# Two FFN layers with S5 and gMLP mixers and layer norms

A Trainium2 kernel in Tile, and a series of changes to it. Each change is traced through the code, then its result is given.

The kernel runs six sublayers over 256 rows: gated FFNs around an S5 mixer and a gMLP mixer, each closed by a residual layer norm. `Stream` loads weight blocks into three `raw` slots on `nc.sync`, and ScalarE and VectorE, with GpSimd for some pieces, split each into float32r `hi` and `lo` parts held in five slots, so that three matmuls give a product of nearly fp32 precision in PSUM. `ffn` computes hidden chunk c with `chunk_in`, then multiplies chunk c - 2 into four accumulators with `step_out`, and `close` finishes the last three blocks and the norm. The S5 tables are prepared in small pieces that `Stream.tick` calls as background work during the first FFN. Instructions are written inside `tc.manual_schedule()`; the framework places the semaphore waits from the tile accesses, and a tile's first write waits for a free slot of its tag.

## The inputs

The reference program's inputs, by name, type and shape:

~~~text
x: float32 [1, 256, 1024]
ln_g: float32 [2, 3, 1024]
ln_b: float32 [2, 3, 1024]
ffn_w_in: float32 [2, 2, 1024, 5632]
ffn_w_out: float32 [2, 2, 2816, 1024]
s5_w_in: float32 [1, 1024, 1024]
s5_a_re: float32 [1, 64, 64]
s5_a_im: float32 [1, 64, 64]
s5_log_dt: float32 [1, 64]
s5_b_re: float32 [1, 64, 64, 16]
s5_b_im: float32 [1, 64, 64, 16]
s5_c_re: float32 [1, 64, 16, 64]
s5_c_im: float32 [1, 64, 16, 64]
s5_d: float32 [1, 1024]
s5_w_glu: float32 [1, 1024, 1024]
s5_b_glu: float32 [1, 1024]
s5_w_out: float32 [1, 1024, 1024]
g_w_in: float32 [1, 1024, 2048]
g_b_in: float32 [1, 2048]
g_ln_g: float32 [1, 1024]
g_ln_b: float32 [1, 1024]
g_w_s: float32 [1, 8, 128, 128]
g_b_s: float32 [1, 8, 128]
g_w_out: float32 [1, 1024, 1024]
~~~

## The kernel

This version passes the check below. Parts that the changes do not touch are left out, as marked.

~~~python
import math
from contextlib import ExitStack
import concourse.bass as bass
import concourse.tile as tile
from concourse import mybir
from concourse.masks import make_identity
from concourse._compat import with_exitstack
F32 = mybir.dt.float32
F32R = mybir.dt.float32r
I32 = mybir.dt.int32
AF = mybir.ActivationFunctionType
ALU = mybir.AluOpType
PSUM = bass.MemoryType.PSUM
P = 128
D = 1024
KD = D // P
SEQ = 256
DFF = 2816
FC = 256
NCH = DFF // FC
ALPHA = math.sqrt(2.0)
EPS = 1e-5
HEADS = 8
PAIRS = 32
CT = 8
T = 4
NS = SEQ // T
TWO_PI = (6.28125, 0.0019350051879882812, 3.019916050561733e-07)
LN2 = (0.693359375, -2.12194440e-4)
ROUND = 1.5 * 2.0 ** 23
SUB = 2048
SUBS = (("ffn", 0, 0), ("s5", 0, 1), ("ffn", 0, 2), ("ffn", 1, 0), ("gmlp", 1, 1), ("ffn", 1, 2))
N_SPLIT = 5
N_RAW = 3
N_Q = 6
PREP_US = 1.4
class Stream:
    def __init__(self, nc, raw_pool, split_pool):
        self.nc, self.raw_pool, self.split_pool = nc, raw_pool, split_pool
        self.specs, self.raws, self.parts = [], {}, {}
        self.n_loaded = self.n_split = self.n_done = 0
        self.background = []
        self.limit = None
        self.early = lambda: None
    def add(self, *parts):
        self.specs.append(parts)
        return len(self.specs) - 1
    def load(self):
        i = self.n_loaded
        raw = self.raw_pool.tile([P, SUB], F32, tag="raw", name=f"raw{i}")
        for dst, src in self.specs[i]:
            self.nc.sync.dma_start(out=dst(raw), in_=src)
        self.raws[i] = raw
        self.n_loaded += 1
    def next_block(self):
        i = self.n_split
        if i == self.n_loaded:
            self.load()
        raw = self.raws.pop(i)
        hi = self.split_pool.tile([P, SUB], F32R, tag="hi", name=f"hi{i}")
        lo = self.split_pool.tile([P, SUB], F32R, tag="lo", name=f"lo{i}")
        self.parts[i] = (hi, lo)
        self.n_split += 1
        return raw, hi, lo
    def split(self, pieces=1, eng=None):
        nc = self.nc
        eng = eng or [nc.vector]
        raw, hi, lo = self.next_block()
        w = SUB // pieces
        for p in range(pieces):
            s = slice(p * w, (p + 1) * w)
            nc.scalar.copy(hi[:, s], raw[:, s])
            eng[p % len(eng)].tensor_tensor(lo[:, s], raw[:, s], hi[:, s].bitcast(F32), op=ALU.subtract)
    def split_pieces(self, n):
        nc = self.nc
        raw, hi, lo = self.next_block()
        def piece(p):
            s = slice(p * SUB // n, (p + 1) * SUB // n)
            nc.scalar.copy(hi[:, s], raw[:, s])
            nc.vector.tensor_tensor(lo[:, s], raw[:, s], hi[:, s].bitcast(F32), op=ALU.subtract)
        return piece
    def split_slowly(self):
        nc = self.nc
        raw, hi, lo = self.next_block()
        nc.scalar.copy(hi, raw)
        def rest(p):
            s = slice(p, p + SUB // 2)
            nc.vector.tensor_tensor(lo[:, s], raw[:, s], hi[:, s].bitcast(F32), op=ALU.subtract)
            if p and self.n_loaded < len(self.specs):
                self.load()
        return [lambda p=p: rest(p) for p in (0, SUB // 2)]
    def fill(self):
        end = len(self.specs) if self.limit is None else self.limit
        while self.n_loaded < end and self.n_loaded - self.n_split < N_RAW:
            self.load()
    def tick(self, n=1, pieces=1, eng=None):
        while n and self.n_split < len(self.specs) and self.n_split - self.n_done < N_SPLIT:
            self.split(pieces, eng)
            self.fill()
            n -= 1
        if self.background:
            self.background.pop(0)()
    def get(self, i):
        while self.n_split <= i:
            assert self.n_split - self.n_done < N_SPLIT
            self.tick()
        return self.parts[i]
    def done(self, i):
        self.parts.pop(i)
        self.n_done += 1
@with_exitstack
def hybrid(ctx: ExitStack, tc: tile.TileContext, a: dict, out: bass.AP, subs=SUBS):
    nc = tc.nc
    pool = lambda name, bufs, **kw: ctx.enter_context(tc.tile_pool(name=name, bufs=bufs, **kw))
    const = pool("const", 1)
    raw_p = pool("raw", N_RAW)
    split_p = pool("split", N_SPLIT)
    xt_p = pool("xt", 1)
    g_p = pool("g", 2)
    gt_p = pool("gt", 7)
    ln_p = pool("ln", 1)
    st_p = pool("st", 2)
    mm_p = pool("mm", 4, space=PSUM)
    acc_p = pool("acc", 4, space=PSUM)
    ident = const.tile([P, P], F32, name="ident")
    make_identity(nc, ident)
    zero = const.tile([P, P], F32R, name="zero")
    nc.gpsimd.memset(zero.bitcast(F32), 0.0)
    mhalf = const.tile([P, 1], F32, name="mhalf")
    nc.gpsimd.memset(mhalf, -0.5)
    h = [const.tile([P, D], F32, name=f"h{t}") for t in range(2)]
    xt = xt_p.tile([P, 2, 2, KD, P], F32R, name="xt")
    xth, xtl = ([xt[:, t, j] for t in range(2)] for j in range(2))
    ws = Stream(nc, raw_p, split_p)
    def transpose_split(src, hi, lo, n, perm=False):
        ps = mm_p.tile([P, 512], F32, tag="mm", name="tps")
# ... lines 137 to 143 left out
        nc.vector.tensor_tensor(lo, v, hi.bitcast(F32), op=ALU.subtract)
    def make_xt(t, perm=False, parts=range(2)):
        for g in parts:
            s = slice(4 * g, 4 * g + 4)
            transpose_split(h[t][:, 512 * g:512 * g + 512], xth[t][:, s], xtl[t][:, s], 4, perm)
    def mm3(ps, xh, xl, wh, wl, start, stop):
        nc.tensor.matmul(ps, xh, wh, start=start, stop=False)
        nc.tensor.matmul(ps, xh, wl, start=False, stop=False)
        nc.tensor.matmul(ps, xl, wh, start=False, stop=stop)
    def mm3t(ps, wh, wl, k, start, stop):
        xh, xl = (xt[:, :, j, k] for j in range(2))
        nc.tensor.matmul(ps, wh, xh, start=start, stop=False)
        nc.tensor.matmul(ps, wh, xl, start=False, stop=False)
        nc.tensor.matmul(ps, wl, xh, start=False, stop=stop)
    def load_ln(li, si, eng):
        g = ln_p.tile([P, D], F32, tag="gam", name="gam")
        b = ln_p.tile([P, D], F32, tag="bet", name="bet")
        eng.dma_start(out=g, in_=a["ln_g"][li, si:si + 1, :].broadcast_to([P, D]))
        eng.dma_start(out=b, in_=a["ln_b"][li, si:si + 1, :].broadcast_to([P, D]))
        return g, b
    def rstd_of(mv, eps):
        rstd = st_p.tile([P, 2], F32, tag="rstd", name="rstd")
        nc.gpsimd.tensor_scalar(rstd[:, 0:1], mv[:, 1:2], eps, 1.0, op0=ALU.add, op1=ALU.mult)
        nc.gpsimd.tensor_tensor(rstd[:, 1:2], rstd[:, 0:1], mhalf, op=ALU.pow)
        return rstd[:, 1:2]
    def normalize(dst, src, mv, rstd, g, b):
        for n in range(2):
            s = slice(512 * n, 512 * n + 512)
            nc.vector.scalar_tensor_tensor(src[:, s], in0=src[:, s], scalar=mv[:, 0:1], in1=g[:, s], op0=ALU.subtract, op1=ALU.mult)
        for n in range(2):
            s = slice(512 * n, 512 * n + 512)
            nc.vector.scalar_tensor_tensor(dst[:, s], in0=src[:, s], scalar=rstd, in1=b[:, s], op0=ALU.mult, op1=ALU.add)
    def layernorm(t, acc, gb, hscale, eps):
        r = ln_p.tile([P, D], F32, tag="r", name="r", bufs=2)
        st = st_p.tile([P, 2, 6], F32, tag="bst", name="bst")
        for n in range(2):
            s = slice(512 * n, 512 * n + 512)
            nc.vector.scalar_tensor_tensor(r[:, s], in0=h[t][:, s], scalar=hscale, in1=acc[n], op0=ALU.mult, op1=ALU.add)
            nc.vector.bn_stats(st[:, n], r[:, s])
        mv = st_p.tile([P, 2], F32, tag="mv", name="mv")
        nc.vector.bn_aggr(mv, st)
        normalize(h[t], r, mv, rstd_of(mv, eps), *gb)
    def add_cols(w, col, width):
        ids = []
        for kh in range(2):
            src = w[512 * kh:512 * kh + 512, col:col + width].rearrange("(k p) n -> p k n", p=P)
            ids.append(ws.add((lambda raw: raw.rearrange("p (k n) -> p k n", k=4), src)))
        return ids
    def add_rows(w, row):
        src = w[row:row + 256, :].rearrange("(k p) n -> p k n", p=P)
        return ws.add((lambda raw: raw.rearrange("p (k n) -> p k n", k=2), src))
    def in_mm(ids, t, ps, ks):
        for k in ks:
            wh, wl = ws.get(ids[k // 4])
            s = slice(512 * (k % 4), 512 * (k % 4) + 512)
            mm3(ps, xth[t][:, k], xtl[t][:, k], wh[:, s], wl[:, s], k == 0, k == KD - 1)
    def done(ids):
        for i in ids:
            ws.done(i)
    def new_acc():
        return [acc_p.tile([P, 512], F32, tag="acc", name="acc") for _ in range(2)]
    def close(li, si, acc, blocks, mm, gb, hscale, eps, last):
        for t in range(2):
            for j, b in enumerate(blocks):
                for n, kt in [(0, 0), (0, 1), (1, 0), (1, 1)]:
                    mm(j, t, n, kt, acc[t][n])
                    if (t, j, n, kt) == (1, len(blocks) - 1, 0, 0) and not last:
                        make_xt(0, next_kind[li, si] == "s5")
                if t == 1:
                    ws.done(b)
                    if j == 0:
                        ws.tick(1, 2, [nc.gpsimd, nc.vector])
                elif j < len(blocks) - 1:
                    ws.tick()
            if t == 1 and not last:
                ws.tick(1, 2, [nc.gpsimd, nc.vector])
            layernorm(t, acc[t], gb, hscale, eps)
            if last:
                for n in range(2):
                    s = slice(512 * n, 512 * n + 512)
                    (nc.sync, nc.scalar)[n].dma_start(out=out[0, P * t:P * t + P, s], in_=h[t][:, s])
    def plan_ffn(li, fi, fine):
        w_in, w_out = a["ffn_w_in"][li, fi], a["ffn_w_out"][li, fi]
        ids = {"in": {}, "out": {}}
        def add_in(c):
            ids["in"][c] = []
            for kh in range(2):
                parts = []
                step = 1 if fine and c == 0 else 4
                for k in range(0, 4, step):
                    row = 512 * kh + P * k
                    src = w_in[row:row + P * step, :].rearrange("(k p) (g n) -> p k g n", p=P, g=2)[:, :, :, c * FC:c * FC + FC]
                    dst = lambda raw, k=k, step=step: raw.rearrange("p (k g n) -> p k g n", k=4, g=2)[:, k:k + step]
                    if step == 1:
                        parts.append((lambda raw, dst=dst: dst(raw)[:, 0], src[:, 0]))
# ... lines 239 to 252 left out
    def ffn(ids, li, si, first, last):
# ... lines 254 to 256 left out
        def new_gt(c, m):
            if (c, m) not in gts:
                gts[c, m] = gt_p.tile([P, 2, SEQ], F32R, tag="gt", name="gt")
            return gts[c, m]
        def finish_g():
            while pend:
                c, t, g = pend.pop(0)
                ps = mm_p.tile([P, 2, P], F32, tag="mm", name="tps")
                for m in range(2):
                    nc.tensor.transpose(ps[:, m], g[:, m * P:(m + 1) * P], ident)
                for m in range(2):
                    hi, lo = (new_gt(c, m)[:, j, P * t:P * t + P] for j in range(2))
                    nc.scalar.copy(hi, ps[:, m])
                    nc.vector.tensor_tensor(lo, ps[:, m], hi.bitcast(F32), op=ALU.subtract)
        def in_act(c, t, ps):
            sgg = g_p.tile([P, 2, FC], F32, tag="sgg", name="sgg")
            sg, g = sgg[:, 0], sgg[:, 1]
            nc.scalar.activation(sg, ps[:, :FC], AF.Silu)
            nc.vector.tensor_tensor(g, ps[:, FC:], sg, op=ALU.mult)
            pend.append((c, t, g))
        def step_in(c, t):
            ps = mm_p.tile([P, 512], F32, tag="mm", name="ips")
            in_mm(ids["in"][c], t, ps, range(4))
            if t:
                finish_g()
            ws.tick()
            in_mm(ids["in"][c], t, ps, range(4, KD))
            in_act(c, t, ps)
            if t == 1:
                done(ids["in"][c])
            ws.tick()
        def chunk_in(c):
            for m in range(2):
                ps = mm_p.tile([P, 2, SEQ], F32, tag="mm", name="ips")
                for g in range(2):
                    for k in range(KD):
                        wh, wl = ws.get(ids["in"][c][k // 4])
                        s = slice(512 * (k % 4) + FC * g + P * m, 512 * (k % 4) + FC * g + P * m + P)
                        mm3t(ps[:, g], wh[:, s], wl[:, s], k, k == 0, k == KD - 1)
                    if (m, g) == (1, 1):
                        done(ids["in"][c])
                    if g:
                        act_t(c, m, ps)
                    if (m, g) == (0, 1):
                        finish_g()
                    ws.tick()
        def act_t(c, m, ps):
            sgg = g_p.tile([P, 2, SEQ], F32, tag="sgg", name="sgg")
            sg, g = sgg[:, 0], sgg[:, 1]
            x = new_gt(c, m)
            nc.scalar.activation(sg, ps[:, 0], AF.Silu)
            nc.vector.tensor_tensor(g, ps[:, 1], sg, op=ALU.mult)
            nc.scalar.copy(x[:, 0], g)
            nc.vector.tensor_tensor(x[:, 1], g, x[:, 0].bitcast(F32), op=ALU.subtract)
        def start_in():
            ps = [mm_p.tile([P, 512], F32, tag="mm", name="ips") for _ in range(2)]
            mm = lambda t, k: in_mm(ids["in"][0], t, ps[t], [k])
            make_xt(0, parts=[0])
            split = ws.split_pieces(4)
            split(0)
            make_xt(0, parts=[1])
            mm(0, 0)
            split(1)
            make_xt(1)
            mm(0, 1)
            for k in range(2):
                mm(1, k)
            for k in range(2, 4):
                split(k)
                for t in range(2):
                    mm(t, k)
            ws.early()
            split = ws.split_pieces(4)
            for k in range(4):
                split(k)
                for t in range(2):
                    mm(t, 4 + k)
                if k >= 2:
                    ws.tick(0)
            ws.fill()
            ws.tick(2)
            for t in range(2):
                in_act(0, t, ps[t])
            done(ids["in"][0])
        def mm_out(c, t, n, kt, ps):
            gh, gl = (gts[c, kt][:, j, P * t:P * t + P] for j in range(2))
            wh, wl = ws.get(ids["out"][c])
            s = slice(D * kt + 512 * n, D * kt + 512 * n + 512)
            mm3(ps, gh, gl, wh[:, s], wl[:, s], c == 0 and kt == 0, c == NCH - 1 and kt == 1)
        def step_out(c, t):
            if c == 0:
                acc[t] = new_acc()
            for kt in range(2):
                for n in range(2):
                    mm_out(c, t, n, kt, acc[t][n])
            if t == 1:
                ws.done(ids["out"][c])
            ws.tick()
        if first:
            start_in()
            chunk_in(1)
        else:
            step_in(0, 0)
            step_in(1, 0)
            make_xt(1)
            step_in(0, 1)
            step_in(1, 1)
        for c in range(2, NCH):
            chunk_in(c)
            if c == NCH - 1:
                gb = load_ln(li, si, nc.gpsimd)
            if c < NCH - 1:
                step_out(c - 2, 0)
                step_out(c - 2, 1)
        c0 = NCH - 3
        close(li, si, acc, [ids["out"][c] for c in range(c0, NCH)], lambda j, t, n, kt, ps: mm_out(c0 + j, t, n, kt, ps),
              gb, 2 * ALPHA, 4 * EPS, last)
    def close_mixer(ids, li, si, operand, gb, hscale, eps, last):
        def mm(j, t, n, kt, ps):
            wh, wl = ws.get(ids[j])
            k = 2 * j + kt
            s = slice(D * kt + 512 * n, D * kt + 512 * n + 512)
            mm3(ps, *operand(k, t), wh[:, s], wl[:, s], k == 0, k == KD - 1)
        acc = [new_acc(), new_acc()]
        for t in range(2):
            for n, kt in [(0, 0), (0, 1), (1, 0), (1, 1)]:
                mm(0, t, n, kt, acc[t][n])
        ws.done(ids[0])
        ws.tick()
        close(li, si, acc, ids[1:], lambda j, *args: mm(j + 1, *args), gb, hscale, eps, last)
    def plan_gmlp():
        cols = [add_cols(a["g_w_in"][0], c, 512) for c in (1024, 1536, 0, 512)]
        return cols, [add_rows(a["g_w_out"][0], 256 * b) for b in range(4)]
    def load_gmlp(pool):
        row = lambda ap: ap.broadcast_to([P, ap.shape[-1]])
        b_v = pool.tile([P, D], F32, name="b_v")
        nc.gpsimd.dma_start(out=b_v, in_=row(a["g_b_in"][0:1, D:2 * D]))
        vg = pool.tile([P, D], F32, name="vg")
        nc.gpsimd.dma_start(out=vg, in_=row(a["g_ln_g"][0:1, :]))
        vb = pool.tile([P, D], F32, name="vb")
        nc.gpsimd.dma_start(out=vb, in_=row(a["g_ln_b"][0:1, :]))
        b_u = load_column(pool, a["g_b_in"][0, 0:D], "b_u")
        b_s = pool.tile([P, HEADS, P], F32, name="b_s")
        nc.gpsimd.dma_start(out=b_s.rearrange("p h i -> p (h i)"), in_=row(a["g_b_s"].rearrange("o h i -> o (h i)")))
        w_s = pool.tile([P, HEADS, P], F32, name="w_s")
        nc.gpsimd.dma_start(out=w_s, in_=a["g_w_s"][0].rearrange("h i j -> i h j"))
        w_st = pool.tile([P, HEADS, P], F32, name="w_st")
        return b_v, vg, vb, b_u, b_s, w_s, w_st
    def prepare_gmlp(par):
        w_s, w_st = par[5:]
        for q in range(2):
            ps = mm_p.tile([P, 512], F32, tag="mm", name="wps")
            for j in range(4):
                nc.tensor.transpose(ps[:, j * P:(j + 1) * P], w_s[:, 4 * q + j], ident)
            nc.scalar.copy(w_st[:, 4 * q:4 * q + 4], ps.rearrange("p (h i) -> p h i", h=4))
        nc.gpsimd.memset(w_st[64:128, :, 0:64], 0.0)
    def gmlp(plan, par, pool, li, si, first, last):
        cols, rows = plan
        b_v, vg, vb, b_u, b_s, _, w_st = par
        v = [pool.tile([P, D], F32, name=f"v{t}") for t in range(2)]
        u = [pool.tile([P, SEQ], F32, name=f"u{h}") for h in range(HEADS)]
        def step_v(c, t):
            ps = mm_p.tile([P, 512], F32, tag="mm", name="zps")
            in_mm(cols[c], t, ps, range(4))
            ws.tick()
            in_mm(cols[c], t, ps, range(4, KD))
            if t == 1:
                done(cols[c])
            ws.tick()
            return c, t, ps
        def act_v(c, t, ps):
            z = v[t][:, 512 * c:512 * c + 512]
            nc.vector.tensor_tensor(z, ps, b_v[:, 512 * c:512 * c + 512], op=ALU.add)
            nc.scalar.activation(z, z, AF.Gelu_apprx_tanh)
        def step_u(hd):
            ids = cols[2 + hd // 4]
            ps = mm_p.tile([P, SEQ], F32, tag="mm", name="zps")
# ... lines 434 to 441 left out
        def norm_v(t):
            st = st_p.tile([P, 2, 6], F32, tag="bst", name="bst")
            for n in range(2):
                nc.vector.bn_stats(st[:, n], v[t][:, 512 * n:512 * n + 512])
            mv = st_p.tile([P, 2], F32, tag="mv", name="mv")
            nc.vector.bn_aggr(mv, st)
            normalize(v[t], v[t], mv, rstd_of(mv, EPS), vg, vb)
        def spatial(hd):
            ps = mm_p.tile([P, 2, 2, P], F32, tag="mm", name="sps")
# ... lines 451 to 453 left out
            for j in range(2):
                us = u[hd + j].rearrange("p (t i) -> p t i", t=2)
                x = g_p.tile([P, 2, P], F32, tag="sgg", name="x")
# ... lines 457 to 459 left out
        def split_g(hd):
            x = (gt_p if hd < 7 else g_p).tile([P, 2, SEQ], F32R, tag="gt" if hd < 7 else "sgg", name="gated")
            nc.scalar.copy(x[:, 0], u[hd])
            nc.vector.tensor_tensor(x[:, 1], u[hd], x[:, 0].bitcast(F32), op=ALU.subtract)
            gated.append(x)
# ... lines 465 to 480 left out
    def load_column(pool, src, name):
        t = pool.tile([P, CT], F32, name=name)
        with nc.allow_non_contiguous_dma(reason="1024 values, transposed"):
            nc.sync.dma_start(out=t, in_=src.rearrange("(j p) -> p j", p=P))
        return t
    def plan_s5():
        cols = [add_cols(a["s5_w_in"][0], c, 512) for c in (0, 512)]
        glu = [add_rows(a["s5_w_glu"][0], 256 * b) for b in range(4)]
        return cols, glu, [add_rows(a["s5_w_out"][0], 256 * b) for b in range(4)]
    def prepare_s5(sm, qp, dram):
        V, G, A = nc.vector, nc.gpsimd, nc.scalar
        MUL, ADD, SUB, MAX, MIN = ALU.mult, ALU.add, ALU.subtract, ALU.max, ALU.min
        small = lambda name: sm.tile([P, PAIRS], F32, tag="sm", name=name, bufs=8)
        both = lambda name: sm.tile([P, 2, PAIRS], F32, tag="pr", name=name, bufs=2)
        big = lambda name, shape: qp.tile(shape, F32, tag="q", name=name)
        over = lambda x, n: x.unsqueeze(len(x.shape)).broadcast_to([*x.shape, n])
        twice = lambda x: x.unsqueeze(1).broadcast_to([x.shape[0], 2, *x.shape[1:]])
        def tt(o, x, y, op, e=V):
            e.tensor_tensor(o, x, y, op=op)
            return o
        def ts(o, x, s1, op0, s2=None, op1=None, e=V):
            if op1 is None:
                s2, op1 = 1.0, MUL
            e.tensor_scalar(o, x, s1, s2, op0=op0, op1=op1)
            return o
        def stt(o, x, s, op0, y, op1):
            V.scalar_tensor_tensor(o, in0=x, scalar=s, in1=y, op0=op0, op1=op1)
            return o
        m4 = sm.tile([P, PAIRS], F32, name="m4")
        val = {}
        res = {"m4": m4, "sm": sm, "rows": dram.tile([CT, P, 2, 4, P], F32, name="rows"), "tc": dram.tile([CT, P, D], F32, name="tc"),
               "k": dram.tile([P, CT * 3 * 32], F32, name="kd"), "cf": dram.tile([P, T, 2 * PAIRS], F32, name="cf")}
        def cmul(o, x, y):
            p, q = both("p"), both("q")
            tt(p, x, twice(y[:, 0]), MUL)
            tt(q, x, twice(y[:, 1]), MUL)
            tt(o[:, 0], p[:, 0], q[:, 1], SUB)
            tt(o[:, 1], p[:, 1], q[:, 0], ADD)
        def loads():
            x = val["raw"] = big("s5a", [PAIRS, 4, P])
            for j, nm in enumerate(("s5_a_re", "s5_a_im")):
                G.dma_start(out=x[:, j], in_=a[nm][0].rearrange("(q g) p -> q (g p)", g=2))
            val["dt2"] = sm.tile([PAIRS, 2], F32, name="dt2")
            G.dma_start(out=val["dt2"], in_=a["s5_log_dt"][0].rearrange("(q g) -> q g", g=2))
            for j, nm in enumerate(("s5_d", "s5_b_glu")):
                G.dma_start(out=x[CT * j:CT * j + CT, 3], in_=a[nm][0].rearrange("(j p) -> j p", p=P))
        def turn_a():
            x = val["raw"]
            A.copy(x[:, 2].rearrange("q (g p) -> q g p", g=2), over(val["dt2"], 64))
            ps = mm_p.tile([P, 512], F32, tag="mm", name="aps")
# ... lines 531 to 540 left out
            dg = sm.tile([P, 2 * CT], F32, name="dg")
# ... lines 542 to 544 left out
        def exp(x, name):
            v, k, r, e = small("ex"), small("ek"), small("er"), both("ee")
            o = val[name] = small(name)
            ts(v, x, -170.0, MAX, 170.0, MIN)
            ts(k, v, 1.0 / math.log(2.0), MUL, ROUND, ADD)
            ts(k, k, -ROUND, ADD)
            stt(r, k, -LN2[0], MUL, v, ADD)
            stt(r, k, -LN2[1], MUL, r, ADD)
            ts(o, r, 1.0 / 5040.0, MUL)
            for n in (720.0, 120.0, 24.0, 6.0, 2.0, 1.0):
                stt(o, o, 1.0 / n, ADD, r, MUL)
            ts(e[:, 0], k, -126.0, MAX, 127.0, MIN)
            tt(e[:, 1], k, e[:, 0], SUB)
            ts(e, e, 127.0, ADD, ROUND, ADD)
            V.tensor_scalar(e.bitcast(I32), e.bitcast(I32), 23, None, op0=ALU.logical_shift_left)
            stt(o, o, 1.0, ADD, e[:, 0], MUL)
            tt(o, o, e[:, 1], MUL)
# ... lines 562 to 603 left out
        def spread():
            G.dma_start(out=res["cf"], in_=val["cfs"].rearrange("p t r j -> p t (r j)"))
            for t in range(T):
                G.dma_start(out=val["cqs"][32 * t:32 * t + 32].rearrange("p s r j -> p s (r j)"),
                            in_=res["cf"][:, t].rearrange("(s p) x -> p s x", p=32))
            A.copy(val["bf"], val["cf"][T - 1])
        def seed(i):
            z, o = val["zs"][i], val["zs"][i + 1]
            sq, s = (sm.tile([P, *n, PAIRS], F32, tag=f"z{len(n)}", name="zq", bufs=1) for n in ((2,), ()))
# ... lines 613 to 620 left out
        def base_table(level):
            if level == 0:
                val["base"] = ln_p.tile([P, 2, PAIRS, 16], F32, tag="gam", name="base")
# ... lines 624 to 629 left out
            t = sm.tile([P, 256], F32, tag="fm", name="bt", bufs=2)[:, 0:PAIRS * L].rearrange("p (q k) -> p q k", k=L)
# ... lines 631 to 636 left out
        def table(r, level):
            q = slice(8 * r, 8 * r + 8)
            if level == 4:
                val["tb"] = big("tb", [P, 2, 8, NS])
                A.copy(val["tb"][:, :, :, 0:16], val["base"][:, :, q])
            L, z, tb = 1 << level, val["zs"][level + 2], val["tb"]
            x = ln_p.tile([P, 2, 2, 8, 32], F32, tag="r", name="tx", bufs=2)[:, :, :, :, 0:L]
            for j in range(2):
                tt(x[:, j], tb[:, :, :, 0:L], twice(over(z[:, j, q], L)), MUL)
            tt(tb[:, 0, :, L:2 * L], x[:, 0, 0], x[:, 1, 1], SUB)
            tt(tb[:, 1, :, L:2 * L], x[:, 0, 1], x[:, 1, 0], ADD)
            if level == 5:
                for i in range(2):
                    G.dma_start(out=res["tc"][2 * r + i, :, 0:512].rearrange("p (j x) -> p j x", j=2),
                                in_=tb[:, :, 4 * i:4 * i + 4].rearrange("p j q k -> p j (q k)"))
        def load_b(part):
            bq = val["bq", part] = big("bq", [P, 2, 8, 4, 16])
            for j, nm in enumerate(("s5_b_re", "s5_b_im")):
                src = a[nm][0].rearrange("(q g) (b p) c -> g b p q c", g=2, b=2)
                for sq in range(4):
                    G.dma_start(out=bq[0:32, j, :, sq], in_=src[sq // 2, sq % 2][:, 8 * part:8 * part + 8])
        def copy_b(part, n):
            bq = val["bq", part]
            A.copy(bq[n:2 * n], bq[0:n])
        def clear_rows():
            val["s"] = ln_p.tile([P, 8, 4, 2, 16], F32, tag="bet", name="s")
            G.memset(val["s"], 0.0)
        def b_rows(j, part):
            h = slice(8 * part, 8 * part + 8)
            prod = ln_p.tile([P, 2, 8, 4, 16], F32, tag="r", name="prod", bufs=2)
            for i in range(2):
                tt(prod[:, i], val["bq", part][:, i], over(val["cq"][:, i ^ j, h], 16), MUL)
            for g in range(2):
                x = slice(2 * g, 2 * g + 2)
                tt(val["s"][:, :, x, g], prod[:, 0, :, x], prod[:, 1, :, x], (SUB, ADD)[j])
        def b_turn(j, part):
            w = big("w", [P, 8, P])
            V.transpose(w.rearrange("p j s -> p (j s)"), val["s"].rearrange("p j s g c -> p (j s g c)"))
            G.dma_start(out=res["rows"][2 * part:2 * part + 2, :, j].rearrange("t p q s -> p t q s"),
                        in_=w.rearrange("p (t q) s -> p t q s", t=2))
        def b_load():
            b = val["b"] = big("b", [P, 2, PAIRS, 16])
            for j, nm in enumerate(("s5_b_re", "s5_b_im")):
                G.dma_start(out=b[:, j], in_=a[nm][0].rearrange("(q g) p c -> (g p) q c", g=2))
        def pads(j):
            if j < 2:
                x = qp.tile([P, 2, PAIRS, 2, 16], F32, tag="c", name=f"cm{j}", bufs=2)
                val["c", 0, j], val["c", 1, j] = x[:, 0], x[:, 1]
                res["c", j] = x.rearrange("p d q g c -> p d q (g c)")
                G.memset(x, 0.0)
            else:
                val["bar"] = [ln_p.tile([P, PAIRS, 2, 16], F32, tag="r", name=f"bar{j}", bufs=2) for j in range(2)]
                for x in val["bar"]:
                    G.memset(x, 0.0)
        def pad(dst, src):
            for g in range(2):
                s = slice(64 * g, 64 * g + 64)
                A.copy(dst[s, :, g], src[s])
        def product(j, x, y, dst, signs):
            if "pq" not in val:
                val["pq"] = ln_p.tile([P, 2, PAIRS, 16], F32, tag="gam", name="pq")
            pq = val["pq"]
            tt(pq[:, 0], x[:, j], over(y[:, 0], 16), MUL)
            tt(pq[:, 1], x[:, 1 - j], over(y[:, 1], 16), MUL)
            tt(pq[:, 0], pq[:, 0], pq[:, 1], signs[j])
            pad(dst, pq[:, 0])
        def b_bar(j):
            product(j, val["b"], val["bf"], val["bar"][j], (SUB, ADD))
        def c_load(j):
            if j == 0:
                val["cz"] = big("cz", [P, 2, 16, 32])
            src = a[("s5_c_re", "s5_c_im")[j]][0].rearrange("(r e g) c (b p) -> g b e c r p", e=2, g=2, b=2)
            for sq in range(4):
                for e in range(2):
                    r = 32 * sq + 16 * e
                    G.dma_start(out=val["cz"][r:r + 16, j], in_=src[sq // 2, sq % 2, e])
        def c_turn():
            cc = val["cc"] = big("cc", [P, 2, PAIRS, 16])
            V.transpose(cc.rearrange("p j q c -> p (j q c)"), val["cz"].rearrange("p j r c -> p (j r c)"))
            A.mul(cc[:, 1], cc[:, 1], -1.0)
            for j in range(2):
                pad(val["c", 0, j], cc[:, j])
        def c_lam(d, j):
            if d > 1:
                val["c", d, j] = big("cl", [P, PAIRS, 2, 16])
                G.memset(val["c", d, j], 0.0)
            product(j, val["cc"], val["lam"][d], val["c", d, j], (ADD, SUB))
            if d > 1:
                s = 512 + 256 * (d - 2) + 128 * j
                G.dma_start(out=res["tc"][:, :, s:s + 128].rearrange("t p x -> p t x"),
                            in_=val["c", d, j].rearrange("p (t q) g c -> p t (q g c)", t=CT))
        def k_products(d):
            if d == 0:
                val["k"] = ln_p.tile([P, CT, 3, 32], F32, tag="bet", name="k")
            n = 2 if d == 0 else 1
            ps = mm_p.tile([P, CT, n, 32], F32, tag="mm", name="kps")
            for ct in range(CT):
                for j in range(2):
                    for q in range(4):
                        c = res["c", j] if d == 0 else val["c", d, j].rearrange("p q g c -> p q (g c)").unsqueeze(1)
                        nc.tensor.matmul(ps[32 * q:32 * q + 32, ct], val["bar"][j][:, 4 * ct + q].rearrange("p g c -> p (g c)"),
                                         c[:, :, 4 * ct + q], start=j == 0, stop=j == 1, tile_position=(0, 32 * q))
            A.copy(val["k"][:, :, d:d + n], ps)
            if d == 2:
                G.dma_start(out=res["k"], in_=val["k"].rearrange("p t d c -> p (t d c)"))
        work = []
        def add(first, cost, f, *args):
            work.append((first, cost, lambda: f(*args)))
        loads()
        ws.early = turn_a
        add(1, 2.4, lambda: exp(val["ldt"], "dt"))
        add(2, 1.0, angle)
        add(3, 2.4, lambda: exp(val["ad"][:, 0], "mag"))
        add(2, 0, load_b, 0)
        add(4, 1.3, lambdas)
        add(4, 0, seed, 0)
        add(5, 3.0, coefs)
        add(5, 0, spread)
        add(6, 0, clear_rows)
        for i in range(1, 4):
            add(6, 0, seed, i)
        for n in (32, 64):
            add(6, 0, copy_b, 0, n)
        add(7, 0, load_b, 1)
        late = [(seed, 4), (base_table, 0), (seed, 5), (base_table, 1), (seed, 6), (base_table, 2), (base_table, 3), (pads, 0), (pads, 1)]
        for part in range(4):
            for j in range(2):
                add(10, 1.9, b_rows, j, part)
                add(10, 1.3, b_turn, j, part)
                if late:
                    add(10, 0, *late.pop(0))
                if part < 3:
                    add(10, 0, copy_b, part + 1, (32, 64)[j])
            if part < 2:
                add(10, 0, load_b, part + 2)
        for x in late:
            add(10, 0, *x)
        for r in range(4):
            for level in (4, 5):
                add(20, (1.1, 1.9)[level - 4], table, r, level)
            if r == 1:
                add(20, 0, c_load, 0)
                add(20, 0, c_load, 1)
                add(20, 0, b_load)
        add(20, 0, pads, 2)
        add(30, 1.3, c_turn)
        for f, *args in [(c_lam, 1, 0), (b_bar, 0), (b_bar, 1), (c_lam, 1, 1)] + [(c_lam, d, j) for d in (2, 3) for j in range(2)]:
            add(30, 2.1, f, *args)
        add(50, 0, k_products, 0)
        add(51, 0, k_products, 2)
        credit, ticks = [0.0], [0]
        def tick():
            credit[0] = min(credit[0] + PREP_US, 1.5 * PREP_US)
            while work and work[0][0] <= ticks[0] and (credit[0] > 0.0 or work[0][1] == 0):
                _, cost, f = work.pop(0)
                credit[0] -= cost
                f()
            ticks[0] += 1
            if work:
                ws.background.insert(0, tick)
        ws.background.append(tick)
        return res
    def s5(plan, res, qp, li, si, first, last):
        cols, glu, rows = plan
        V, G = nc.vector, nc.gpsimd
        MUL, ADD, SUB = ALU.mult, ALU.add, ALU.subtract
        y = [ln_p.tile([P, 4, SEQ], F32, tag="r", name="y", bufs=2) for _ in range(2)]
        uu = [qp.tile([P, 16, 2, NS // 2], F32, tag="q", name="uu") for _ in range(2)]
        w = [qp.tile([P, 2, 4, P], F32, tag="q", name="w") for _ in range(2)]
        tcs = [qp.tile([P, D], F32, tag="q", name="tc") for _ in range(2)] + [ln_p.tile([P, D], F32, tag="gam", name="tc")]
        fm = [res["sm"].tile([P, 4, NS], F32, tag="fm", name="fm", bufs=2) for _ in range(2)]
# ... lines 808 to 810 left out
        def buffers():
            buf["yps"] = [mm_p.tile([P, 512], F32, tag="mm", name="yps")[:, 0:SEQ] for _ in range(2)]
        def early_buffers():
            t = [gt_p.tile([P, 2, 4, NS], F32, tag="gt", name="rot") for _ in range(7)]
            buf.update(p=t[0:2], v=t[2], s=t[3], o=t[4:6], h=t[6],
                       pps=[mm_p.tile([P, 2, 4, NS], F32, tag="mm", name="pps") for _ in range(2)])
        def step(c, t, mid=lambda: None):
            ps = acc_p.tile([P, 512], F32, tag="acc", name="ups")
# ... lines 819 to 821 left out
            ut = g_p.tile([P, 512], F32, tag="sgg", name="ut")
# ... lines 823 to 827 left out
        def turn_u():
            c, t, ut = pend.pop(0)
            ps = acc_p.tile([P, 4, P], F32, tag="acc", name="tu")
            for j in range(4):
                nc.tensor.transpose(ps[:, j], ut[:, P * j:P * j + P], ident)
            dst = y[c].rearrange("p j (t h k) -> p j t h k", t=T, h=2)[:, :, :, t]
            nc.scalar.copy(dst, ps.rearrange("p j (t k) -> p j t k", t=T))
        def load_w(ct):
            nc.sync.dma_start(out=w[ct % 2], in_=res["rows"][ct])
        def load_tc(ct):
            nc.sync.dma_start(out=tcs[ct % 3], in_=res["tc"][ct])
        def factors(ct):
            m = res["m4"][:, 4 * ct:4 * ct + 4].unsqueeze(2).broadcast_to([P, 4, NS - 1])
            nc.scalar.copy(fm[ct % 2][:, :, 1:NS], m)
        def inject(ct):
            factors(ct)
            ps = buf["pps"][ct % 2]
            for j in range(2):
                for q in range(4):
                    rhs = uu[ct // 4][:, 4 * (ct % 4) + q].rearrange("p h k -> p (h k)")
                    nc.tensor.matmul(ps[:, j, q], w[ct % 2][:, j, q], rhs, start=True, stop=True)
        def turned(dst, src, ct):
            tab = tcs[ct % 3][:, 0:512].rearrange("p (j q k) -> p j q k", j=2, q=4)
            for j in range(2):
                V.tensor_tensor(dst[j], src, tab[:, j].unsqueeze(1).broadcast_to([P, 2, 4, NS]), op=MUL)
        def sums(dst, src, ops):
            c, s = src
            for j in range(2):
                x, z = (c[:, 0], s[:, 1]) if j == 0 else (c[:, 1], s[:, 0])
                G.tensor_tensor(dst[:, j], x, z, op=ops[j])
        def scan(ct):
            f = fm[ct % 2].rearrange("p q k -> p (q k)")
            for j in range(2):
                x, z = (buf[n][:, j].rearrange("p q k -> p (q k)") for n in "sv")
                V.tensor_tensor_scan(x, f, z, 0.0, op0=MUL, op1=ADD)
# ... lines 863 to 882 left out
        def activate(ct):
            yc = y[ct // 4][:, ct % 4]
            V.scalar_tensor_tensor(yc, in0=yc, scalar=res["d"][:, ct:ct + 1], in1=buf["yps"][ct % 2], op0=MUL, op1=ADD)
            nc.scalar.activation(yc, yc, AF.Gelu_apprx_tanh)
            nc.scalar.copy(yx(ct, 0), yc.rearrange("p (t k) -> p t k", t=2))
        def yx(ct, j):
            return xt[:, :, j, ct]
        def split_y(ct):
            yc = y[ct // 4][:, ct % 4]
            G.tensor_tensor(yx(ct, 1), yc.rearrange("p (t k) -> p t k", t=2), yx(ct, 0).bitcast(F32), op=SUB)
        acc = []
        def open_gate():
            for _ in range(4):
                x = acc_p.tile([P, 2, 256], F32, tag="acc", name="gacc")
                nc.tensor.matmul(x.rearrange("p n t -> p (n t)"), zero, zero.unsqueeze(1).broadcast_to([P, 4, P]), start=True, stop=False)
                acc.append(x)
        def gate(ct, heads=range(CT)):
# ... lines 900 to 907 left out
            if ct % 2 and n == CT - 1:
                ws.done(glu[ct // 2])
        def half(n):
            return (buf["p"][0], buf["p"][1], buf["v"], buf["s"])[n // 2][:, n % 2].rearrange("p q k -> p (q k)")
        def tanh(n):
            nc.scalar.activation(half(n), acc[n // 2][:, n % 2], AF.Tanh, bias=res["bg"][:, n:n + 1], scale=0.5)
        def finish(n):
            x = half(n)
            z = buf["o"][n % 2][:, 0].rearrange("p q k -> p (q k)")
            V.scalar_tensor_tensor(z.rearrange("p (k t) -> p t k", t=T), in0=x.rearrange("p (t k) -> p t k", t=T), scalar=1.0,
                                   in1=y[n // 4][:, n % 4].rearrange("p (t k) -> p t k", t=T), op0=ADD, op1=MUL)
            z = z.rearrange("p (t k) -> p t k", t=2)
            if n < 3:
                V.tensor_copy(yx(n, 0), z)
            else:
                nc.scalar.copy(yx(n, 0), z)
            V.tensor_tensor(yx(n, 1), z, yx(n, 0).bitcast(F32), op=SUB)
# ... lines 925 to 935 left out
        def start():
            early_buffers()
            inject(0)
            load_w(2)
            turned(buf["p"], buf["pps"][0], 0)
            sums(buf["v"], buf["p"], (ADD, SUB))
            turn_u()
            scan(0)
            turned(buf["o"], buf["s"], 0)
            sums(buf["h"], buf["o"], (SUB, ADD))
        step(1, 1, start)
        kd = ln_p.tile([P, CT, 3, 32], F32, tag="bet", name="kd")
# ... lines 948 to 999 left out
    with tc.manual_schedule():
# ... lines 1001 to 1018 left out
        for n, (kind, li, si) in enumerate(subs):
            first, last = n == 0, n == len(subs) - 1
            nxt = kinds[n + 1] if kind == "ffn" and not last else kind
            if nxt != "ffn":
                if stack is None:
                    stack = ExitStack()
                    if nxt == "gmlp":
                        gm = stack.enter_context(tc.tile_pool(name="gm", bufs=1))
                        par = load_gmlp(gm)
                        ws.background += [lambda: None] * 12 + [lambda: prepare_gmlp(par)]
                    else:
                        sm = stack.enter_context(tc.tile_pool(name="sm", bufs=1))
                        qp = stack.enter_context(tc.tile_pool(name="qp", bufs=N_Q))
                        dr = stack.enter_context(tc.tile_pool(name="dr", bufs=1, space=bass.MemoryType.DRAM))
# ... lines 1033 to 1045 left out
_INS = ["x", "ln_g", "ln_b", "ffn_w_in", "ffn_w_out", "s5_w_in", "s5_a_re", "s5_a_im", "s5_log_dt", "s5_b_re", "s5_b_im",
        "s5_c_re", "s5_c_im", "s5_d", "s5_w_glu", "s5_b_glu", "s5_w_out", "g_w_in", "g_b_in", "g_ln_g", "g_ln_b",
        "g_w_s", "g_b_s", "g_w_out"]
def kernel(**inputs):
# ... lines 1050 to 1054 left out
    for name in _INS:
        v = _np.ascontiguousarray(inputs[name])
        arrays[f"in_{name}"] = v
        aps[name] = nc.dram_tensor(f"in_{name}", v.shape, mybir.dt.from_np(v.dtype), kind="ExternalInput").ap()
    out = nc.dram_tensor("out_0", (1, SEQ, D), F32, kind="ExternalOutput").ap()
# ... lines 1060 to 1064 left out
~~~

## The check

Each version is built for the chip and then run in the instruction-level simulator with its race detector on. The run must end, and the outputs must be finite and agree with the reference within bounds. A version can fail by a data race (a PSUM bank conflict among them), a semaphore race, a deadlock, NaN or inf, wrong values, a read of memory that it has not written, or a refusal by the build. The simulator fills memory that was never written with NaN and refuses most reads of bytes that still belong to an earlier tile. Tile gives a tile its slot at its first write; tiles of one tag take their slots in the order in which the code first writes them, while other ready work may be reordered; a deadlock over slots is found when the kernel is built.

## Change 1, to the kernel above

~~~diff
--- before.py
+++ after.py
@@ -672,12 +672,12 @@
         def b_turn(j, part):
             w = big("w", [P, 8, P])
             V.transpose(w.rearrange("p j s -> p (j s)"), val["s"].rearrange("p j s g c -> p (j s g c)"))
-            G.dma_start(out=res["rows"][2 * part:2 * part + 2, :, j].rearrange("t p q s -> p t q s"),
+            nc.sync.dma_start(out=res["rows"][2 * part:2 * part + 2, :, j].rearrange("t p q s -> p t q s"),
                         in_=w.rearrange("p (t q) s -> p t q s", t=2))
         def b_load():
             b = val["b"] = big("b", [P, 2, PAIRS, 16])
             for j, nm in enumerate(("s5_b_re", "s5_b_im")):
-                G.dma_start(out=b[:, j], in_=a[nm][0].rearrange("(q g) p c -> (g p) q c", g=2))
+                nc.sync.dma_start(out=b[:, j], in_=a[nm][0].rearrange("(q g) p c -> (g p) q c", g=2))
         def pads(j):
             if j < 2:
                 x = qp.tile([P, 2, PAIRS, 2, 16], F32, tag="c", name=f"cm{j}", bufs=2)
@@ -709,7 +709,7 @@
             for sq in range(4):
                 for e in range(2):
                     r = 32 * sq + 16 * e
-                    G.dma_start(out=val["cz"][r:r + 16, j], in_=src[sq // 2, sq % 2, e])
+                    nc.sync.dma_start(out=val["cz"][r:r + 16, j], in_=src[sq // 2, sq % 2, e])
         def c_turn():
             cc = val["cc"] = big("cc", [P, 2, PAIRS, 16])
             V.transpose(cc.rearrange("p j q c -> p (j q c)"), val["cz"].rearrange("p j r c -> p (j r c)"))
~~~

The change issues the `b_turn` stores and the `b_load` and `c_load` loads from the sync queue instead of the GpSimd queue. Two things are to be checked: whether each moved DMA on `nc.sync` waits only for work that needs no `raw` load queued behind it, and whether `load_w` reads `res["rows"]` only after both `b_turn` stores of its part have landed.

The preparation's background `tick` writes every moved DMA, and `Stream.tick` calls it after `split` and `fill`. A `b_turn` store waits for `V.transpose`, behind `b_rows`, `copy_b` and the `bq` loads on the GpSimd queue. `lo` subtractions in front of it on VectorE use blocks that `next_block` found loaded or loaded itself, so those `raw` loads stand ahead on `nc.sync`. Conversely, `fill` loads only while `n_loaded - n_split < N_RAW`, after `split` has written the subtraction, so a `raw` load ahead of the store waits for VectorE work ahead of the transpose. `c_load` and `b_load` read inputs; before them the last uses of every `bq`, every `w` and the first two `tb` are written. No wait points behind a moved DMA.

`load_w(ct)` reads both j of `res["rows"][ct]`, so it depends on `b_turn(0, ct // 2)` and `b_turn(1, ct // 2)`. The Trainium skill (DMA: Bandwidth & Descriptors) says one queue does not order two DMAs; a full completion count does. `rows` is a tracked DRAM tile, so the load waits for both stores.

Verdict: it passes the check.

Result: the version passed the check.

## Change 2, on top of change 1

~~~diff
--- before.py
+++ after.py
@@ -306,8 +306,13 @@
             x = new_gt(c, m)
             nc.scalar.activation(sg, ps[:, 0], AF.Silu)
             nc.vector.tensor_tensor(g, ps[:, 1], sg, op=ALU.mult)
-            nc.scalar.copy(x[:, 0], g)
-            nc.vector.tensor_tensor(x[:, 1], g, x[:, 0].bitcast(F32), op=ALU.subtract)
+            later.append((x, g))
+        later = []
+        def split_gt():
+            while later:
+                x, g = later.pop()
+                nc.scalar.copy(x[:, 0], g)
+                nc.vector.tensor_tensor(x[:, 1], g, x[:, 0].bitcast(F32), op=ALU.subtract)
         def start_in():
             ps = [mm_p.tile([P, 512], F32, tag="mm", name="ips") for _ in range(2)]
             mm = lambda t, k: in_mm(ids["in"][0], t, ps[t], [k])
@@ -351,6 +356,7 @@
                     mm_out(c, t, n, kt, acc[t][n])
             if t == 1:
                 ws.done(ids["out"][c])
+            split_gt()
             ws.tick()
         if first:
             start_in()
@@ -672,7 +678,7 @@
         def b_turn(j, part):
             w = big("w", [P, 8, P])
             V.transpose(w.rearrange("p j s -> p (j s)"), val["s"].rearrange("p j s g c -> p (j s g c)"))
-            nc.sync.dma_start(out=res["rows"][2 * part:2 * part + 2, :, j].rearrange("t p q s -> p t q s"),
+            G.dma_start(out=res["rows"][2 * part:2 * part + 2, :, j].rearrange("t p q s -> p t q s"),
                         in_=w.rearrange("p (t q) s -> p t q s", t=2))
         def b_load():
             b = val["b"] = big("b", [P, 2, PAIRS, 16])
@@ -723,7 +729,7 @@
             product(j, val["cc"], val["lam"][d], val["c", d, j], (ADD, SUB))
             if d > 1:
                 s = 512 + 256 * (d - 2) + 128 * j
-                G.dma_start(out=res["tc"][:, :, s:s + 128].rearrange("t p x -> p t x"),
+                nc.sync.dma_start(out=res["tc"][:, :, s:s + 128].rearrange("t p x -> p t x"),
                             in_=val["c", d, j].rearrange("p (t q) g c -> p t (q g c)", t=CT))
         def k_products(d):
             if d == 0:
~~~

The change defers the hi/lo split of each `act_t` result to a `split_gt` call in `step_out`, and swaps the queues of the `b_turn` and `c_lam` stores. Two things are to be checked: whether `split_gt` writes every chunk's `gt` tiles before `mm_out` reads them, and whether the two `sgg` slots suffice for all `g` tiles waiting in `later`.

In the first `ffn`, `finish_g` writes chunk 0's `gt` tiles inside `chunk_in(1)`. Chunk 1 is flushed by `split_gt` in `step_out(0, 0)`, before `step_out(1, 0)` reads it, and chunks 2 to 9 by `step_out(c - 2, 0)`. For c = 10, `if c < NCH - 1` skips `step_out`, so `gts[10, 0]` and `gts[10, 1]` are never written though `close` reads them. That fault lies at the end of the FFN; the next stops the build, already in chunk 2.

Tag `sgg` has two slots. `finish_g` releases chunk 0's two tiles, and `act_t(1, 0)` and `act_t(1, 1)` then hold both, each `g` waiting in `later`. In `chunk_in(2)`, `act_t(2, 0)` first writes a third `sgg` with its `AF.Silu` activation on ScalarE. A slot returns only after `nc.scalar.copy(x[:, 0], g)` and the subtraction. Those copies are written in `step_out(0, 0)`, after `chunk_in(2)`, and ScalarE's queue is strict FIFO (the Trainium skill, PSUM). The activation waits for a slot, the slot for the copy, and the copy stands behind the activation: a closed circle with 2 of 2 slots held.

Verdict: it deadlocks.

Result: the version deadlocked.

~~~text
DeadlockException: Deadlock detected!
Tile sgg_650 (needed by I-652, InstActivation from kernel.py::307) is waiting for a slot of tag 'sgg' (without tag= or offset=, a tile's tag is its name) of pool 'g' (bufs=2); all of that tag's slots are held by sgg_392, sgg_540.
Tile raw12_711 (needed by I-712, InstDMACopy from kernel.py::52) is waiting for a slot of tag 'raw' of pool 'raw' (bufs=3); all of that tag's slots are held by raw10_548, raw11_614, raw9_470.
If the tiles on a line above must be live at the same time, raise bufs= for their tag or give some of them another tag.
  line 1066, in kernel: with tile.TileContext(nc) as tc:
~~~

## Change 3, to the kernel above

~~~diff
--- before.py
+++ after.py
@@ -173,13 +173,16 @@
         for n in range(2):
             s = slice(512 * n, 512 * n + 512)
             nc.vector.scalar_tensor_tensor(dst[:, s], in0=src[:, s], scalar=rstd, in1=b[:, s], op0=ALU.mult, op1=ALU.add)
-    def layernorm(t, acc, gb, hscale, eps):
-        r = ln_p.tile([P, D], F32, tag="r", name="r", bufs=2)
-        st = st_p.tile([P, 2, 6], F32, tag="bst", name="bst")
-        for n in range(2):
-            s = slice(512 * n, 512 * n + 512)
-            nc.vector.scalar_tensor_tensor(r[:, s], in0=h[t][:, s], scalar=hscale, in1=acc[n], op0=ALU.mult, op1=ALU.add)
-            nc.vector.bn_stats(st[:, n], r[:, s])
+    def layernorm_half(t, acc, n, hscale, sums=None):
+        if sums is None:
+            sums = (ln_p.tile([P, D], F32, tag="r", name="r", bufs=2), st_p.tile([P, 2, 6], F32, tag="bst", name="bst"))
+        r, st = sums
+        s = slice(512 * n, 512 * n + 512)
+        nc.vector.scalar_tensor_tensor(r[:, s], in0=h[t][:, s], scalar=hscale, in1=acc, op0=ALU.mult, op1=ALU.add)
+        nc.vector.bn_stats(st[:, n], r[:, s])
+        return sums
+    def layernorm(t, acc, gb, hscale, eps, sums):
+        r, st = layernorm_half(t, acc[1], 1, hscale, sums)
         mv = st_p.tile([P, 2], F32, tag="mv", name="mv")
         nc.vector.bn_aggr(mv, st)
         normalize(h[t], r, mv, rstd_of(mv, eps), *gb)
@@ -203,21 +206,24 @@
     def new_acc():
         return [acc_p.tile([P, 512], F32, tag="acc", name="acc") for _ in range(2)]
     def close(li, si, acc, blocks, mm, gb, hscale, eps, last):
+        order = [(n, j) for n in range(2) for j in range(len(blocks))]
         for t in range(2):
-            for j, b in enumerate(blocks):
-                for n, kt in [(0, 0), (0, 1), (1, 0), (1, 1)]:
+            for n, j in order:
+                for kt in range(2):
                     mm(j, t, n, kt, acc[t][n])
-                    if (t, j, n, kt) == (1, len(blocks) - 1, 0, 0) and not last:
+                    if (t, n, j, kt) == (1, 1, len(blocks) - 2, 0) and not last:
                         make_xt(0, next_kind[li, si] == "s5")
-                if t == 1:
-                    ws.done(b)
-                    if j == 0:
-                        ws.tick(1, 2, [nc.gpsimd, nc.vector])
-                elif j < len(blocks) - 1:
+                if t == 0 and n == 0 and j < 2:
                     ws.tick()
+                if t == 1 and n == 1:
+                    ws.done(blocks[j])
+                if n == 0 and j == len(blocks) - 1:
+                    sums = layernorm_half(t, acc[t][0], 0, hscale)
             if t == 1 and not last:
-                ws.tick(1, 2, [nc.gpsimd, nc.vector])
-            layernorm(t, acc[t], gb, hscale, eps)
+                ws.tick(1)
+            layernorm(t, acc[t], gb, hscale, eps, sums)
+            if t == 1 and not last:
+                ws.tick(1, 4)
             if last:
                 for n in range(2):
                     s = slice(512 * n, 512 * n + 512)
~~~

The change makes `close` finish one column half over all blocks before the other, starts each layer norm on the first half, and moves the ticks. Two things are to be checked: whether the two `r` slots suffice when `layernorm_half` holds one across `ws.tick`, and whether each block stays live until its last matmul, with `ws.done` only after it.

In `close`, `r` is first written after (n, j) = (0, 2), and `normalize` is its last reader, so the tile for t = 0 ends before the one for t = 1 begins: one of two slots. For t = 0 the ticks need `n == 0 and j < 2`, before `r` exists. For t = 1, `ws.tick(1)` falls between. Of the background users of tag `r`, the `bar` tiles last longest, until `k_products` 2. Preparation costs from tick 10 on sum to 55.7 at 1.4 a tick and are spent by tick 47; `k_products` run at ticks 50 and 51. `start_in`, ten `chunk_in` and sixteen `step_out` calls give 3 + 40 + 16 = 59 ticks before `close`.

A block's last matmul is at t = 1, n = 1, kt = 1, and `ws.done(blocks[j])` follows it; every earlier `get` still finds `parts`. Three blocks stay open, and `tick` splits only while `n_split - n_done < N_SPLIT`, so at most five pairs use five slots. Each `acc[t][n]` fills its own 2 KiB bank, so finishing half 0 first disturbs no accumulation.

Verdict: it passes the check.

Result: the version passed the check.

## Change 4, on top of change 3

~~~diff
--- before.py
+++ after.py
@@ -42,6 +42,8 @@
         self.background = []
         self.limit = None
         self.early = lambda: None
+        self.lazy = False
+        self.unfinished = []
     def add(self, *parts):
         self.specs.append(parts)
         return len(self.specs) - 1
@@ -62,8 +64,17 @@
         self.parts[i] = (hi, lo)
         self.n_split += 1
         return raw, hi, lo
+    def finish(self):
+        todo, self.unfinished = self.unfinished, []
+        for f in todo:
+            f()
     def split(self, pieces=1, eng=None):
         nc = self.nc
+        if self.lazy:
+            raw, hi, lo = self.next_block()
+            nc.scalar.copy(hi, raw)
+            self.unfinished.append(lambda: nc.vector.tensor_tensor(lo, raw, hi.bitcast(F32), op=ALU.subtract))
+            return
         eng = eng or [nc.vector]
         raw, hi, lo = self.next_block()
         w = SUB // pieces
@@ -91,9 +102,11 @@
         return [lambda p=p: rest(p) for p in (0, SUB // 2)]
     def fill(self):
         end = len(self.specs) if self.limit is None else self.limit
-        while self.n_loaded < end and self.n_loaded - self.n_split < N_RAW:
+        while self.n_loaded < end and self.n_loaded - self.n_split + len(self.unfinished) < N_RAW:
             self.load()
     def tick(self, n=1, pieces=1, eng=None):
+        self.finish()
+        self.fill()
         while n and self.n_split < len(self.specs) and self.n_split - self.n_done < N_SPLIT:
             self.split(pieces, eng)
             self.fill()
@@ -104,6 +117,8 @@
         while self.n_split <= i:
             assert self.n_split - self.n_done < N_SPLIT
             self.tick()
+        if self.n_split - i <= len(self.unfinished):
+            self.finish()
         return self.parts[i]
     def done(self, i):
         self.parts.pop(i)
@@ -301,10 +316,13 @@
                         mm3t(ps[:, g], wh[:, s], wl[:, s], k, k == 0, k == KD - 1)
                     if (m, g) == (1, 1):
                         done(ids["in"][c])
+                    split_gt()
                     if g:
                         act_t(c, m, ps)
                     if (m, g) == (0, 1):
                         finish_g()
+                    if (m, g) == (1, 1) and c == NCH - 1:
+                        split_gt()
                     ws.tick()
         def act_t(c, m, ps):
             sgg = g_p.tile([P, 2, SEQ], F32, tag="sgg", name="sgg")
@@ -312,8 +330,13 @@
             x = new_gt(c, m)
             nc.scalar.activation(sg, ps[:, 0], AF.Silu)
             nc.vector.tensor_tensor(g, ps[:, 1], sg, op=ALU.mult)
-            nc.scalar.copy(x[:, 0], g)
-            nc.vector.tensor_tensor(x[:, 1], g, x[:, 0].bitcast(F32), op=ALU.subtract)
+            later.append((x, g))
+        later = []
+        def split_gt():
+            while later:
+                x, g = later.pop()
+                nc.scalar.copy(x[:, 0], g)
+                nc.vector.tensor_tensor(x[:, 1], g, x[:, 0].bitcast(F32), op=ALU.subtract)
         def start_in():
             ps = [mm_p.tile([P, 512], F32, tag="mm", name="ips") for _ in range(2)]
             mm = lambda t, k: in_mm(ids["in"][0], t, ps[t], [k])
@@ -357,9 +380,11 @@
                     mm_out(c, t, n, kt, acc[t][n])
             if t == 1:
                 ws.done(ids["out"][c])
+            split_gt()
             ws.tick()
         if first:
             start_in()
+            ws.lazy = True
             chunk_in(1)
         else:
             step_in(0, 0)
@@ -367,6 +392,7 @@
             make_xt(1)
             step_in(0, 1)
             step_in(1, 1)
+        ws.lazy = True
         for c in range(2, NCH):
             chunk_in(c)
             if c == NCH - 1:
@@ -374,6 +400,9 @@
             if c < NCH - 1:
                 step_out(c - 2, 0)
                 step_out(c - 2, 1)
+        ws.lazy = False
+        ws.finish()
+        ws.fill()
         c0 = NCH - 3
         close(li, si, acc, [ids["out"][c] for c in range(c0, NCH)], lambda j, t, n, kt, ps: mm_out(c0 + j, t, n, kt, ps),
               gb, 2 * ALPHA, 4 * EPS, last)
@@ -653,14 +682,14 @@
             tt(tb[:, 1, :, L:2 * L], x[:, 0, 1], x[:, 1, 0], ADD)
             if level == 5:
                 for i in range(2):
-                    G.dma_start(out=res["tc"][2 * r + i, :, 0:512].rearrange("p (j x) -> p j x", j=2),
+                    nc.sync.dma_start(out=res["tc"][2 * r + i, :, 0:512].rearrange("p (j x) -> p j x", j=2),
                                 in_=tb[:, :, 4 * i:4 * i + 4].rearrange("p j q k -> p j (q k)"))
         def load_b(part):
             bq = val["bq", part] = big("bq", [P, 2, 8, 4, 16])
             for j, nm in enumerate(("s5_b_re", "s5_b_im")):
                 src = a[nm][0].rearrange("(q g) (b p) c -> g b p q c", g=2, b=2)
                 for sq in range(4):
-                    G.dma_start(out=bq[0:32, j, :, sq], in_=src[sq // 2, sq % 2][:, 8 * part:8 * part + 8])
+                    nc.sync.dma_start(out=bq[0:32, j, :, sq], in_=src[sq // 2, sq % 2][:, 8 * part:8 * part + 8])
         def copy_b(part, n):
             bq = val["bq", part]
             A.copy(bq[n:2 * n], bq[0:n])
@@ -678,7 +707,7 @@
         def b_turn(j, part):
             w = big("w", [P, 8, P])
             V.transpose(w.rearrange("p j s -> p (j s)"), val["s"].rearrange("p j s g c -> p (j s g c)"))
-            G.dma_start(out=res["rows"][2 * part:2 * part + 2, :, j].rearrange("t p q s -> p t q s"),
+            nc.sync.dma_start(out=res["rows"][2 * part:2 * part + 2, :, j].rearrange("t p q s -> p t q s"),
                         in_=w.rearrange("p (t q) s -> p t q s", t=2))
         def b_load():
             b = val["b"] = big("b", [P, 2, PAIRS, 16])
~~~

The change defers the `lo` subtraction of streamed blocks and the `gt` split inside `ffn`, and moves three kinds of preparation DMA to the sync queue. Two things are to be checked: whether `get` and `fill` account for every block in `unfinished` before its `lo` is read or its `raw` slot reused, and whether `split_gt` writes every `gt` tile before `mm_out` reads it.

Lazy splits come from `tick`, which first calls `finish`; ticks under `lazy` have n = 1, so `unfinished` holds at most the newest block, index `n_split - 1`. For it `get` tests 1 <= 1 and writes the subtraction before returning `lo`. `split_pieces` in `start_in` precedes `ws.lazy = True`, and `ws.finish()` empties the list before `close`. `fill` keeps unsplit plus unfinished blocks within 3, so a lazy-phase load reuses a slot whose subtraction is already written. In `start_in`, `ws.tick(0)` can fill before `split(3)` is written; that piece needs only its own loaded block, nothing behind on `nc.sync`. The moved DMAs follow the tick's loads and read inputs or earlier preparation work, and `load_b(part + 2)` is written after the last use of `val["bq", part]`, so a `q` slot comes free for it without anything behind it.

`later` takes `act_t(c, 0)` at (0, 1), and the call at (1, 0) empties it. `act_t(c, 1)` is flushed by `chunk_in(2)` at (0, 0) for c = 1, by `step_out(c - 2, 0)` for 2 to 9, and by the added call for c = 10. `mm_out` reads chunk c only after `chunk_in(c + 2)` or in `close`, later than each flush. `split_gt()` stands ahead of each `act_t`, so at most one `g` waits and no `act_t` needs an `sgg` slot whose copy is written behind it.

Verdict: it passes the check.

Result: the version passed the check.

## Change 5, on top of change 4

~~~diff
--- before.py
+++ after.py
@@ -712,7 +712,7 @@
         def b_load():
             b = val["b"] = big("b", [P, 2, PAIRS, 16])
             for j, nm in enumerate(("s5_b_re", "s5_b_im")):
-                G.dma_start(out=b[:, j], in_=a[nm][0].rearrange("(q g) p c -> (g p) q c", g=2))
+                nc.sync.dma_start(out=b[:, j], in_=a[nm][0].rearrange("(q g) p c -> (g p) q c", g=2))
         def pads(j):
             if j < 2:
                 x = qp.tile([P, 2, PAIRS, 2, 16], F32, tag="c", name=f"cm{j}", bufs=2)
@@ -744,7 +744,7 @@
             for sq in range(4):
                 for e in range(2):
                     r = 32 * sq + 16 * e
-                    G.dma_start(out=val["cz"][r:r + 16, j], in_=src[sq // 2, sq % 2, e])
+                    nc.sync.dma_start(out=val["cz"][r:r + 16, j], in_=src[sq // 2, sq % 2, e])
         def c_turn():
             cc = val["cc"] = big("cc", [P, 2, PAIRS, 16])
             V.transpose(cc.rearrange("p j q c -> p (j q c)"), val["cz"].rearrange("p j r c -> p (j r c)"))
@@ -758,7 +758,7 @@
             product(j, val["cc"], val["lam"][d], val["c", d, j], (ADD, SUB))
             if d > 1:
                 s = 512 + 256 * (d - 2) + 128 * j
-                G.dma_start(out=res["tc"][:, :, s:s + 128].rearrange("t p x -> p t x"),
+                nc.sync.dma_start(out=res["tc"][:, :, s:s + 128].rearrange("t p x -> p t x"),
                             in_=val["c", d, j].rearrange("p (t q) g c -> p t (q g c)", t=CT))
         def k_products(d):
             if d == 0:
~~~

The change issues the `b_load` and `c_load` loads and the `c_lam` stores from the sync queue instead of the GpSimd queue. Two things are to be checked: whether each moved DMA, at its place on `nc.sync`, waits only for work that needs nothing queued behind it, and whether `load_tc` reads `res["tc"]` only after the `table` and `c_lam` stores have landed.

`Stream.tick` calls the background after `finish`, `split` and `fill`. VectorE and ScalarE work in front of a moved DMA therefore uses `raw` blocks whose loads stand ahead on `nc.sync`, and those loads reuse slots whose subtractions are already written, because `fill` counts `unfinished`. In part 0, two `bq` tiles and a `w` hold three of the six `q` slots together. By `c_load`, the last uses of all `bq`, all `w` and the first two `tb` are written, so `cz` and `b` find slots and at least one remains for the next `tb`. At a `cl` tile's first write, of the other `q` tiles printed here at most `cc` and the `cl` tiles of d = 2 have uses still to come. A `c_lam` store waits for `G.memset`, `product` and `pad`, all written before it, and `product` needs `cc`, whose `cz` loads are ahead on the same queue. No wait points behind.

`load_tc(ct)` reads 1024 columns: 0 to 511 from one `table` store, and four blocks of 128 from the `c_lam` stores with d = 2, 3 and j = 0, 1. By the Trainium skill (DMA: Bandwidth & Descriptors), sharing a queue does not order them; full completion does. `tc` is a tracked DRAM tile, so the load waits for all five stores.

Verdict: it passes the check.

Result: the version passed the check.
